# A change to a kernel

A Trainium2 kernel in Tile. Each change is traced through the code before it is run; then its result is given, and at the end why.

## The inputs

From the reference program:

~~~python
D_MODEL = 2048
BATCH = 1
SEQ = 256
DEPTH = 2
GRID_W = 64
HEAD_DIM = 128
MIX_WIDTH = D_MODEL
EPS = 1e-6
A_WIDTH = MIX_WIDTH // 2
A_GROUPS = 8
A_GROUP_DIM = A_WIDTH // A_GROUPS
CHUNK = 128
B_WIDTH = MIX_WIDTH - A_WIDTH
HYENA_ORDER = 2
HYENA_EMB = 33
HYENA_BANDS = (HYENA_EMB - 1) // 2
HYENA_FFN = 64
HYENA_TARGET = 1e-2
HYENA_FAST = 0.3
HYENA_SLOW = 1.5
AB_IN = 2 * A_WIDTH + (HYENA_ORDER + 1) * B_WIDTH
C_WIDTH = MIX_WIDTH // 2
C_HEADS = C_WIDTH // HEAD_DIM
NA_KH = 8
NA_KW = 16
D_WIDTH = MIX_WIDTH - C_WIDTH
D_HEADS = 8
D_HALF = D_WIDTH // (2 * D_HEADS)
Q_BLOCK = 128
ROPE_THETA = 10000.0
CD_IN = 3 * C_WIDTH + 3 * D_WIDTH
D_FF = 256 * ((8 * D_MODEL // 3 + 255) // 256)
N_EVEN = (DEPTH + 1) // 2
N_ODD = DEPTH // 2
kernel_name = 'hybrid_gmlp_hyena_natten_diffattn_encoder'
_first_inputs = setup_inputs
~~~

The reference program's inputs, by name, type and shape:

~~~text
x: float32 [1, 256, 2048]
norm_mix: float32 [2, 2048]
norm_ffn: float32 [2, 2048]
w_out: float32 [2, 2048, 2048]
ffn_up: float32 [2, 2048, 11264]
ffn_conv_w: float32 [2, 3, 11264]
ffn_conv_b: float32 [2, 11264]
ffn_down: float32 [2, 5632, 2048]
final_norm: float32 [2048]
ab_w_in: float32 [1, 2048, 5120]
a_vnorm: float32 [1, 1024]
a_ws: float32 [1, 8, 128, 128]
a_bs: float32 [1, 8, 128]
b_conv_w: float32 [1, 3, 3072]
b_conv_b: float32 [1, 3072]
b_filt_w1: float32 [1, 33, 64]
b_filt_b1: float32 [1, 64]
b_filt_w2: float32 [1, 64, 64]
b_filt_b2: float32 [1, 64]
b_filt_w3: float32 [1, 64, 4096]
b_filt_freq: float32 [1, 2, 64]
b_skip: float32 [1, 2, 1024]
cd_w_in: float32 [1, 2048, 6144]
c_rpb: float32 [1, 8, 15, 31]
d_lambda: float32 [1, 4, 64]
d_subln: float32 [1, 128]
~~~

## The kernel

This version passes the check below.

~~~python
import math
from collections import deque
from contextlib import ExitStack
import numpy as np
import concourse.bass as bass
import concourse.tile as tile
from concourse import mybir
from concourse.masks import make_identity
from concourse._compat import with_exitstack
F32 = mybir.dt.float32
BF16 = mybir.dt.bfloat16
F32R = mybir.dt.float32r
AF = mybir.ActivationFunctionType
ALU = mybir.AluOpType
AX = mybir.AxisListType
PSUM = bass.MemoryType.PSUM
P = 128
T = 256
NT = 2
D = 2048
NB = 512
KT = D // P
FF = 5632
EPS = 1e-6
AW = 1024
HALF = 512
MAGIC = 12582912.0
TWO_PI = 2.0 * math.pi
C1 = 6.28125
C2 = float(np.float32(TWO_PI - C1) - np.float32(0))
C2 = float((np.float32(C2).view(np.int32) & np.int32(-4096)).view(np.float32))
C3 = TWO_PI - C1 - C2
PI_LIM = 3.1415925
LAM_INIT = 0.8 - 0.6 * math.exp(-0.3 * 1)
FFN_HALVES = [(0, 6), (6, 11)]
OUT_PARTS = [(0, 12), (12, 4)]
N_RAW = 4
N_SPLIT = 4
CK = 2
LEAD_DMA = 6
LEAD_SPLIT = 2
LC_WAIT = 4
WARM = 16
X_AFTER = 5
TAIL = 3
def bc(ap, pos, n):
    u = ap.unsqueeze(pos)
    shape = list(u.shape)
    shape[pos] = n
    return u.to_broadcast(shape)
@with_exitstack
def trunk(ctx: ExitStack, tc: tile.TileContext, A, out, dbg=None):
    nc = tc.nc
    ACT, DVE, PE, POOL = nc.scalar, nc.vector, nc.tensor, nc.gpsimd
    cp = ctx.enter_context(tc.tile_pool(name="cp", bufs=1))
    wp = ctx.enter_context(tc.tile_pool(name="wp", bufs=1))
    ep = ctx.enter_context(tc.tile_pool(name="ep", bufs=1))
    ps = ctx.enter_context(tc.tile_pool(name="ps", bufs=1, space=PSUM))
    uid = [0]
    def nm(s):
        uid[0] += 1
        return f"{s}{uid[0]}"
    def acc_tile():
        return ps.tile([P, NB], F32, tag="acc", name=nm("acc"), bufs=4)
    def tp_tile():
        return ps.tile([P, NB], F32, tag="tp", name=nm("tp"), bufs=4)
    def dump(key, ap):
        if dbg is not None and key in dbg:
            nc.gpsimd.dma_start(dbg[key], ap)
    chunks = []
    def plan(w, k0, nk, c0):
        for k in range(k0, k0 + nk, CK):
            chunks.append((w, k, c0))
    def plan_block(w, c0):
        plan(w, 0, KT, c0)
    w_in = [A["ab_w_in"], A["cd_w_in"]]
    IN0 = [AW, AW + NB, 0, NB]
    for h in range(2):
        IN0 += [2048 + s * 1024 + h * HALF for s in range(3)]
    IN1 = []
    for base in (0, 3072):
        for g in range(2):
            IN1 += [base + s * 1024 + g * NB for s in (2, 0, 1)]
    for layer, cols in enumerate((IN0, IN1)):
        for c0 in cols:
            plan_block(w_in[layer], c0)
        for k0, nk in OUT_PARTS:
            for n in range(4):
                plan(A["w_out"][layer], k0, nk, n * NB)
        for b0, b1 in FFN_HALVES:
            for b in range(b0, b1):
                plan_block(A["ffn_up"][layer], b * NB)
                plan_block(A["ffn_up"][layer], FF + b * NB)
            for n in range(4):
                plan(A["ffn_down"][layer], 4 * b0, 4 * (b1 - b0), n * NB)
    raws, splits = {}, {}
    st = {"dma": 0, "split": 0, "use": 0}
    def issue_dma(i):
        w, k, c0 = chunks[i]
        r = wp.tile([P, CK, NB], F32, tag="raw", name=nm("raw"), bufs=N_RAW)
        for c in range(CK if i == 0 else 1):
            cs = slice(c, c + 1 if i == 0 else CK)
            nc.sync.dma_start(r[:, cs], w[k // CK, c0 // NB][:, cs])
        raws[i] = r
        if X_AFTER <= i < X_AFTER + 4:
            load_x(i - X_AFTER)
    def issue_split(i):
        r = raws.pop(i)
        pool, kind, bufs = (wp, "", N_SPLIT) if i < len(chunks) - TAIL else (st["fin"], "x", TAIL)
        wh = pool.tile([P, CK, NB], F32R, tag="wh" + kind, name=nm("wh"), bufs=bufs)
        wl = pool.tile([P, CK, NB], F32R, tag="wl" + kind, name=nm("wl"), bufs=bufs)
        for c in range(CK if i == 0 else 1):
            cs = slice(c, c + 1 if i == 0 else CK)
            cpy = ACT.copy(wh[:, cs], r[:, cs])
            if i < 2:
                tc.keep_in_program_order(cpy)
            DVE.tensor_tensor(wl[:, cs], r[:, cs], wh[:, cs].bitcast(F32), ALU.subtract)
        splits[i] = (wh, wl)
    def feed(i):
        with tc.high_priority():
            while st["dma"] < min(len(chunks), i + LEAD_DMA):
                issue_dma(st["dma"])
                st["dma"] += 1
            while st["split"] < min(len(chunks), i + LEAD_SPLIT):
                issue_split(st["split"])
                st["split"] += 1
    soon, later = deque(), deque()
    BLOCKED = object()
    def step(q):
        for task in list(q):
            try:
                if next(task) is not BLOCKED:
                    return True
            except StopIteration:
                q.remove(task)
                return True
        return False
    def between():
        for _ in range(len(soon)):
            step(soon)
        if later:
            step(later)
    def settle():
        while soon or later:
            between()
    def gemm(xs, w, k0, c0, first_done=None):
        accs = [acc_tile() for _ in range(NT)]
        n = len(xs)
        held = []
        def products(j, wh, wl, t):
            ts_ = slice(t * P, (t + 1) * P)
            for q in range(CK):
                xh, xl = xs[j + q]()
                first, last = j + q == 0, j + q == n - 1
                PE.matmul(accs[t], lhsT=xh[:, ts_], rhs=wh[:, q], start=first, stop=False)
                PE.matmul(accs[t], lhsT=xh[:, ts_], rhs=wl[:, q], start=False, stop=False)
                mm = PE.matmul(accs[t], lhsT=xl[:, ts_], rhs=wh[:, q], start=False, stop=last)
            return mm
        for j in range(0, n, CK):
            i = st["use"]
            st["use"] += 1
            feed(i)
            assert chunks[i][1:] == (k0 + j, c0), (chunks[i], k0, j, c0)
            wh, wl = splits.pop(i)
            mm = products(j, wh, wl, 0)
            if i >= len(chunks) - TAIL:
                held.append((j, wh, wl))
                continue
            mm = products(j, wh, wl, 1)
            with tc.issue_after(mm.ins):
                if j + CK < n:
                    between()
                elif later:
                    step(later)
        if held:
            first_done(accs[0])
            for h in held:
                products(*h, 1)
        return accs
    class Parts:
        def __init__(self, h, l):
            self.h, self.l, self.done = h, l, set()
        def tile(self, k):
            def get():
                assert k in self.done, k
                return self.h[:, k], self.l[:, k]
            return get
        def tiles(self, n):
            return [self.tile(k) for k in range(n)]
        def wrote(self, k, n=1):
            self.done.update(range(k, k + n))
    def mm3(o, ah, al, bh, bl, start, stop):
        PE.matmul(o, lhsT=ah, rhs=bh, start=start, stop=False)
        PE.matmul(o, lhsT=ah, rhs=bl, start=False, stop=False)
        PE.matmul(o, lhsT=al, rhs=bh, start=False, stop=stop)
    def split_to(hi, lo, src):
        ACT.copy(hi, src)
        DVE.tensor_tensor(lo, src, hi.bitcast(F32), ALU.subtract)
    x_sb = cp.tile([P, NT, D], F32, tag="x", name="x_sb")
    def load_x(n):
        nc.sync.dma_start(
            x_sb[:, :, n * NB:(n + 1) * NB],
            A["x"][:, n * NB:(n + 1) * NB].rearrange("(t p) c -> p t c", p=P))
    gains = cp.tile([P, 4, KT], F32, tag="gains", name="gains")
    ident = cp.tile([P, P], F32, tag="ident", name="ident")
    make_identity(nc, ident)
    nhalf = cp.tile([P, 16], F32, tag="nhalf", name="nhalf")
    POOL.memset(nhalf, -0.5)
    ones = cp.tile([P, 1], F32, tag="ones", name="ones")
    POOL.memset(ones, 1.0)
    hth = cp.tile([P, KT, T], F32R, tag="hth", name="hth")
    htl = cp.tile([P, KT, T], F32R, tag="htl", name="htl")
    def rsqrt_to(dst, ssq, n, width):
        m = ep.tile([P, width], F32, tag="rsq", name=nm("rsq"), bufs=2)
        DVE.tensor_scalar(m, ssq, 1.0 / n, EPS, op0=ALU.mult, op1=ALU.add)
        return POOL.tensor_tensor(dst, m, nhalf[:, :width], ALU.pow)
    def e_tile():
        return ep.tile([P, NB], F32, tag="e", name=nm("e"), bufs=3)
    def junk_tile():
        return ep.tile([P, NB], BF16, tag="junk", name=nm("junk"), bufs=1)
    def split_x(n, xt, ks):
        for k in ks:
            kt = 4 * n + k
            g = gains[:, 0, kt:kt + 1]
            hi = ACT.activation(hth[:, kt], xt[:, k], AF.Copy, scale=g)
            if n == 0:
                tc.keep_in_program_order(hi)
            DVE.scalar_tensor_tensor(htl[:, kt], xt[:, k], g, hth[:, kt].bitcast(F32),
                                     op0=ALU.mult, op1=ALU.subtract)
            n0.h.wrote(kt)
        return hi
    class Norm:
        def __init__(self, gi):
            self.gi = gi
            self.ss = ep.tile([P, NT, 4], F32, tag="ss", name=nm("ss"), bufs=2)
            self.h = Parts(hth, htl)
        def squares(self, n, ts=range(NT)):
            for t in ts:
                ACT.activation(junk_tile(), x_sb[:, t, n * NB:(n + 1) * NB], AF.Square,
                               accum_out=self.ss[:, t, n:n + 1])
        def turn(self, n):
            for j in range(2):
                tp = tp_tile().rearrange("p (k t) -> p k t", k=2)
                tp = [tp[:, 0], tp[:, 1]]
                for q in range(2):
                    kt = 4 * n + 2 * j + q
                    for t in range(NT):
                        PE.transpose(tp[q][:, t * P:(t + 1) * P],
                                     x_sb[:, t, kt * P:(kt + 1) * P], ident)
                for q in range(2):
                    kt = 4 * n + 2 * j + q
                    g = gains[:, self.gi, kt:kt + 1]
                    ACT.activation(hth[:, kt], tp[q], AF.Copy, scale=g)
                    DVE.scalar_tensor_tensor(htl[:, kt], tp[q], g, hth[:, kt].bitcast(F32),
                                             op0=ALU.mult, op1=ALU.subtract)
                    self.h.wrote(kt)
        def turn_soon(self, n):
            def run():
                self.turn(n)
                yield
            soon.append(run())
        def finish(self):
            s = ep.tile([P, NT], F32, tag="ssum", name=nm("ssum"), bufs=2)
            DVE.tensor_reduce(s, self.ss, AX.X, ALU.add)
            self.rs = ep.tile([P, NT], F32, tag="rs", name=nm("rs"), bufs=2)
            return rsqrt_to(self.rs, s, D, NT)
    def add_residual(accs, n, ts=range(NT)):
        for t in ts:
            xs = x_sb[:, t, n * NB:(n + 1) * NB]
            DVE.tensor_tensor(xs, accs[t], xs, ALU.add)
    def evac(accs, rs):
        es = []
        for t in range(NT):
            e = e_tile()
            ACT.activation(e, accs[t], AF.Copy, scale=rs[:, t:t + 1])
            es.append(e)
        return es
    def transposed(es):
        tps = []
        for j in range(2):
            tp = tp_tile().rearrange("p (k t) -> p k t", k=2)
            for q in range(2):
                f = 2 * j + q
                for t in range(NT):
                    PE.transpose(tp[:, q, t * P:(t + 1) * P], es[t][:, f * P:(f + 1) * P], ident)
            tps.append(tp)
        return tps
    def dwconv(es, cw, base, dst):
        tps = transposed(es)
        for f in range(4):
            tp = tps[f // 2][:, f % 2]
            w = cw[:, base + f]
            d = dst[:, f]
            ACT.activation(d, tp, AF.Identity, bias=w[:, 3:4], scale=w[:, 1:2])
            DVE.scalar_tensor_tensor(d[:, 1:T], tp[:, 0:T - 1], w[:, 0:1], d[:, 1:T],
                                     op0=ALU.mult, op1=ALU.add)
            DVE.scalar_tensor_tensor(d[:, 0:T - 1], tp[:, 1:T], w[:, 2:3], d[:, 0:T - 1],
                                     op0=ALU.mult, op1=ALU.add)
    def mixed(mix, k):
        def get():
            while mix[k // 4] is None or k % 4 not in mix[k // 4].done:
                between()
            return mix[k // 4].tile(k % 4)()
        return get
    def out_proj(layer, mix, norm):
        for part, (k0, nk) in enumerate(OUT_PARTS):
            xs = [mixed(mix, k) for k in range(k0, k0 + nk)]
            for n in range(4):
                accs = gemm(xs, A["w_out"][layer], k0, n * NB)
                add_residual(accs, n)
                if part == 1:
                    norm.squares(n)
                    norm.turn_soon(n)
    def ffn(layer, pre, norm, each, ending=None):
        with tc.tile_pool(name=f"ffn{layer}", bufs=1) as fp:
            g = Parts(fp.tile([P, 24, T], F32R, tag="gth", name=nm("gth")),
                      fp.tile([P, 24, T], F32R, tag="gtl", name=nm("gtl")))
            cw = fp.tile([P, 2 * FF // P, 4], F32, tag="cw", name=nm("cw"))
            nc.gpsimd.dma_start(cw, A["ffn_conv"][layer])
            pair = []
            def glu(es, s, c0, k):
                d = fp.tile([P, 4, T], F32, tag=f"cv{s}", name=nm("cv"), bufs=2)
                dwconv(es, cw, c0 // P, d)
                pair.append(d)
                if s == 0:
                    ACT.activation(d, d, AF.Silu)
                else:
                    gt, vt = pair
                    pair.clear()
                    DVE.tensor_tensor(gt, gt, vt, ALU.mult)
                    split_to(g.h[:, k:k + 4], g.l[:, k:k + 4], gt)
                    g.wrote(k, 4)
                yield
            for part, (b0, b1) in enumerate(FFN_HALVES):
                g.done.clear()
                for b in range(b0, b1):
                    for s in range(2):
                        c0 = s * FF + b * NB
                        accs = gemm(pre.h.tiles(KT), A["ffn_up"][layer], 0, c0)
                        if part == 0 and b == 0 and s == 0:
                            pre.finish()
                        soon.append(glu(evac(accs, pre.rs), s, c0, 4 * (b - b0)))
                for n in range(4):
                    end = ending if part == 1 and n == 3 else None
                    accs = gemm(g.tiles(4 * (b1 - b0)), A["ffn_down"][layer], 4 * b0, n * NB,
                                end and (lambda acc: end([acc], 0)))
                    if end:
                        end(accs, 1)
                        continue
                    add_residual(accs, n)
                    if part == 1:
                        norm.squares(n)
                        each(n)
            settle()
    def layer0(pre, norm):
        with ExitStack() as es_:
            mp = es_.enter_context(tc.tile_pool(name="mix0", bufs=1))
            def mt(shape, tag, dt=F32, bufs=1):
                return mp.tile(shape, dt, tag=tag, name=nm(tag), bufs=bufs)
            def mix_tile(i):
                return Parts(mt([P, 4, T], f"mh{i}", F32R), mt([P, 4, T], f"ml{i}", F32R))
            xt = [mt([P, 4, T], f"m{hl}{i}") for i in range(2) for hl in "hl"]
            with tc.high_priority():
                ACT.dma_start(gains, A["gains"])
                for k in range(2):
                    ACT.dma_start(xt[0][:, 2 * k:2 * k + 2], A["xt"][0, :, 2 * k:2 * k + 2])
                for n in range(1, 4):
                    ACT.dma_start(xt[n], A["xt"][n])
                for _ in range(3):
                    issue_dma(st["dma"])
                    st["dma"] += 1
            begin(xt)
            mix = [None] * 3
            w_in = A["ab_w_in"]
            fsm = mt([P, 4], "fsm")
            w1 = mt([33, 64], "w1")
            w2 = mt([64, P], "w2")
            zt = mt([33, T], "ko")
            fh = mt([P, 4, P], "fh", F32R)
            fl = mt([P, 4, P], "fl", F32R)
            gh = mt([P, 4, T], "gh", F32R)
            gl = mt([P, 4, T], "gl", F32R)
            hcw = mt([P, 24, 4], "hcw")
            skip = mt([P, 2, 8], "skip")
            avg = mt([P, AW], "w")
            wst = mt([P, 8, P], "tm")
            bst = mt([P, 8], "bst")
            def load_constants():
                for tl, key in ((fsm, "filt_small"), (w1, "b_filt_w1"), (w2, "filt_w2"), (zt, "filt_z"),
                                (fh, "dft_f_hi"), (fl, "dft_f_lo"), (wst, "a_wst"), (bst, "a_bst")):
                    nc.gpsimd.dma_start(tl, A[key])
                nc.gpsimd.dma_start(avg, A["a_vnorm"].partition_broadcast(P))
                for tl, key in ((hcw, "hy_conv"), (skip, "hy_skip"), (gh, "dft_g_hi"), (gl, "dft_g_lo")):
                    nc.gpsimd.dma_start(tl, A[key])
            CQ = 256
            hs = mt([P, T], "hs")
            hd = mt([P, T], "hd")
            def filt_mlp():
                for _ in range(5):
                    yield
                h = zt
                for i, w in enumerate((w1, w2)):
                    r = P if i else 64
                    pt = tp_tile()[:r, :T]
                    PE.matmul(pt, lhsT=w, rhs=h, start=True, stop=True)
                    a = mt([r, T], "uv")
                    DVE.tensor_scalar(a, pt, fsm[:r, i:i + 1], fsm[:r, 2 + i:3 + i],
                                      op0=ALU.add, op1=ALU.mult)
                    m = mt([r, T], "zh")
                    DVE.tensor_scalar(m, a, 1.0 / TWO_PI, MAGIC, op0=ALU.mult, op1=ALU.add)
                    DVE.tensor_scalar(m, m, MAGIC, None, op0=ALU.subtract)
                    for c in (C1, C2, C3):
                        DVE.scalar_tensor_tensor(a, m, -c, a, op0=ALU.mult, op1=ALU.add)
                    DVE.tensor_scalar(a, a, PI_LIM, -PI_LIM, op0=ALU.min, op1=ALU.max)
                    h = hs if i else mt([64, T], "zl")
                    ACT.activation(h, a, AF.Sin)
                    yield
                    yield
                DVE.memset(hs[64:, 0:1], 0.0)
                DVE.tensor_scalar(hd[:64], hs[:64], -1.0, None, op0=ALU.mult)
                DVE.tensor_copy(hd[64:], hs[64:])
            def forward(ah, al, per):
                pe, po = (tp_tile().rearrange("p (j c) -> p j c", j=2) for _ in range(2))
                for p, o in ((1, po), (0, pe)):
                    for r in range(2):
                        i = (p, r) if per else (p,)
                        mm3(o[:, r], fh[:, 2 * p + r], fl[:, 2 * p + r],
                            ah[(slice(None),) + i], al[(slice(None),) + i], True, True)
                return pe, po
            def butterfly(pe, po, dst):
                t = mt([P, 2, CQ], "ko")
                ACT.copy(t, po)
                DVE.tensor_tensor(dst[:, 0], pe, t, ALU.add)
                DVE.tensor_tensor(dst[:, 1], pe, t, ALU.subtract)
            def filt_unit(half, order, kq, rn):
                for pc in range(2):
                    c0 = half * HALF + pc * CQ
                    win = mt([P, 2, CQ], "uh")
                    w3 = mt([P, CQ], "ul")
                    with tc.issue_after(gate_op.ins):
                        nc.gpsimd.dma_start(win, A["decay"][:, :, c0:c0 + CQ])
                        nc.gpsimd.dma_start(w3, A["filt_w3"][:, order, c0:c0 + CQ])
                    sd = mt([P, 2, 2, CQ], "uv")
                    sdh = mt([P, 2, 2, CQ], "zh", F32R)
                    sdl = mt([P, 2, 2, CQ], "zl", F32R)
                    ha = mt([P, CQ], "ha")
                    for p in range(2):
                        pt = tp_tile().rearrange("p (j c) -> p j c", j=2)
                        for j, h in enumerate((hs, hd)):
                            PE.matmul(pt[:, j], lhsT=h[:, p * P:(p + 1) * P], rhs=w3,
                                      start=True, stop=True)
                        DVE.tensor_tensor(sd[:, p], pt, bc(win[:, p], 1, 2), ALU.mult)
                        split_to(sdh[:, p], sdl[:, p], sd[:, p])
                        ab = mt([P, 2, CQ], "ko")
                        ACT.activation(ab, sd[:, p], AF.Abs)
                        DVE.tensor_tensor(ab[:, 0] if p else ha, ab[:, 0], ab[:, 1], ALU.max)
                    DVE.tensor_tensor(ha, ha, ab[:, 0], ALU.add)
                    yield
                    yield
                    pe, po = forward(sdh, sdl, True)
                    butterfly(pe, po, kq[pc])
                    pn = tp_tile()
                    for q in range(2):
                        PE.matmul(pn[:, q:q + 1], lhsT=ha[:, q * P:(q + 1) * P], rhs=ones,
                                  start=True, stop=True)
                    nrm = mt([P, 2], "nrm")
                    DVE.tensor_scalar(nrm, pn[:, :2], 256.0, None, op0=ALU.mult)
                    DVE.reciprocal(rn[:, 2 * pc:2 * pc + 2], nrm)
                    yield
            def long_conv(half, order, u, kq, rn, dst):
                def back(pc, wh, wl):
                    py = tp_tile().rearrange("p (q s) -> p q s", q=2)
                    for q in range(2):
                        cs = slice(q * P, (q + 1) * P)
                        for i, r in ((0, 0), (1, 0), (0, 1), (1, 1)):
                            mm3(py[:, q], wh[:, i, r, cs], wl[:, i, r, cs],
                                gh[:, 2 * i + r], gl[:, 2 * i + r], i + r == 0, i + r == 2)
                        f = 2 * pc + q
                        ACT.activation(dst[:, f], u[:, f], AF.Copy,
                                       scale=skip[:, order, 4 * half + f:4 * half + f + 1])
                        dv = dst[:, f].rearrange("p (s two) -> p two s", two=2)
                        DVE.scalar_tensor_tensor(dv, py[:, q].rearrange("p (two s) -> p two s", two=2), rn[:, f:f + 1], dv,
                                                 op0=ALU.mult, op1=ALU.add)
                for pc in range(2):
                    uh = mt([P, 2, CQ], "uh", F32R)
                    ul = mt([P, 2, CQ], "ul", F32R)
                    tu = tp_tile().rearrange("p (j c) -> p j c", j=2)
                    for q in range(2):
                        uv_ = u[:, 2 * pc + q].rearrange("p (s two) -> p two s", two=2)
                        for p in range(2):
                            PE.transpose(tu[:, p, q * P:(q + 1) * P], uv_[:, p], ident)
                    split_to(uh, ul, tu)
                    yield
                    pe, po = forward(uh, ul, False)
                    uv = mt([P, 2, 2, CQ], "uv")
                    butterfly(pe, po, uv)
                    k = kq[pc]
                    w = mt([P, 2, 2, CQ], "w")
                    tm = mt([P, 2, 2, CQ], "tm")
                    DVE.tensor_tensor(tm, k, uv, ALU.mult)
                    DVE.tensor_tensor(w[:, :, 0], tm[:, :, 0], tm[:, :, 1], ALU.add)
                    DVE.tensor_tensor(tm[:, :, 0], k[:, :, 0], uv[:, :, 1], ALU.mult)
                    DVE.tensor_tensor(tm[:, :, 1], k[:, :, 1], uv[:, :, 0], ALU.mult)
                    DVE.tensor_tensor(w[:, :, 1], tm[:, :, 0], tm[:, :, 1], ALU.subtract)
                    wh = mt([P, 2, 2, CQ], "zh", F32R)
                    wl = mt([P, 2, 2, CQ], "zl", F32R)
                    split_to(wh, wl, w)
                    for _ in range(LC_WAIT):
                        yield
                    back(pc, wh, wl)
                    yield
            def spatial(n, gu, gv):
                for j in range(2):
                    sp = tp_tile().rearrange("p (g t c) -> p g t c", g=2, t=2)
                    for q in range(2):
                        g = 2 * j + q
                        PE.matmul(sp[:, q], lhsT=wst[:, 4 * n + g],
                                  rhs=gv[:, :, g * P:(g + 1) * P], start=True, stop=True)
                        us = gu[:, :, g * P:(g + 1) * P]
                        DVE.scalar_tensor_tensor(us, sp[:, q], bst[:, 4 * n + g:4 * n + g + 1], us,
                                                 op0=ALU.add, op1=ALU.mult)
                yield
                yield
                for j, tp in enumerate(transposed([gu[:, t] for t in range(NT)])):
                    if mix[n] is None:
                        mix[n] = mix_tile(n)
                    split_to(mix[n].h[:, 2 * j:2 * j + 2], mix[n].l[:, 2 * j:2 * j + 2], tp)
                mix[n].wrote(0, 4)
                yield
            kqs, rns = {}, {}
            def filt(half, order, tags):
                kq = [mt([P, 2, 2, CQ], tg) for tg in tags]
                rn = mt([P, 4], f"rn{half}{order}")
                kqs[half, order], rns[half, order] = kq, rn
                yield from filt_unit(half, order, kq, rn)
            gate = mt([P, 1], "gate")
            gate_op = POOL.tensor_copy(gate, xt[3][:, 3, T - 1:])
            with tc.issue_after(gate_op.ins):
                load_constants()
            later.append(filt_mlp())
            later.append(filt(0, 0, ("ka0", "ka1")))
            later.append(filt(0, 1, ("kb0", "kb1")))
            later.append(filt(1, 0, ("mh3", "ml3")))
            gvs = []
            ssv = mt([P, NT, 2], "ssv")
            for n in range(2):
                accs = gemm(pre.h.tiles(KT), w_in, 0, AW + n * NB)
                if n == 0:
                    pre.finish()
                gv = mt([P, NT, NB], ("cx0", "cx1")[n])
                for t in range(NT):
                    ACT.activation(gv[:, t], accs[t], AF.Gelu, scale=pre.rs[:, t:t + 1])
                    ACT.activation(junk_tile(), gv[:, t], AF.Square, accum_out=ssv[:, t, n:n + 1])
                gvs.append(gv)
            sv = mt([P, NT], "sv")
            DVE.tensor_reduce(sv, ssv, AX.X, ALU.add)
            rsv = mt([P, NT], "rsv")
            rsqrt_to(rsv, sv, AW, NT)
            for n in range(2):
                for t in range(NT):
                    DVE.scalar_tensor_tensor(gvs[n][:, t], gvs[n][:, t], rsv[:, t:t + 1],
                                             avg[:, n * NB:(n + 1) * NB],
                                             op0=ALU.mult, op1=ALU.mult)
            for n in range(2):
                accs = gemm(pre.h.tiles(KT), w_in, 0, n * NB)
                gu = mt([P, NT, NB], "cx2")
                for t in range(NT):
                    ACT.activation(gu[:, t], accs[t], AF.Gelu, scale=pre.rs[:, t:t + 1])
                later.appendleft(spatial(n, gu, gvs[n]))
            mix.append(None)
            def conv_task(es, s, half, cx):
                d = mt([P, 4, T], f"cx{s}")
                dwconv(es, hcw, s * 8 + half * 4, d)
                cx[("u", 0) if s == 0 else s] = d
                yield
            def filt_late(half, order, tags):
                while (0, 0) not in convolved:
                    yield BLOCKED
                yield from filt(half, order, tags)
            def order_task(half, order, cx):
                while ("u", order) not in cx:
                    yield BLOCKED
                u = cx["u", order]
                yield from long_conv(half, order, u, kqs[half, order], rns[half, order], u)
                convolved.add((half, order))
                while order + 1 not in cx:
                    yield BLOCKED
                d = cx[order + 1]
                DVE.tensor_tensor(d, d, u, ALU.mult)
                if order == 0:
                    cx["u", 1] = d
                else:
                    m = mix[2 + half] = mix_tile(2 + half)
                    split_to(m.h, m.l, d)
                    m.wrote(0, 4)
                yield
            cxs = [{}, {}]
            convolved = set()
            later.append(order_task(0, 0, cxs[0]))
            later.append(filt_late(1, 1, ("ka0", "ka1")))
            later.append(order_task(0, 1, cxs[0]))
            later.append(order_task(1, 0, cxs[1]))
            later.append(order_task(1, 1, cxs[1]))
            for half in range(2):
                for s in range(3):
                    accs = gemm(pre.h.tiles(KT), w_in, 0, 2048 + s * 1024 + half * HALF)
                    soon.append(conv_task(evac(accs, pre.rs), s, half, cxs[half]))
            out_proj(0, mix, norm)
    def layer1(pre, norm):
        with ExitStack() as es_:
            mp = es_.enter_context(tc.tile_pool(name="mix1", bufs=1))
            def mt(shape, tag, dt=F32, bufs=1):
                return mp.tile(shape, dt, tag=tag, name=nm(tag), bufs=bufs)
            mix = [Parts(mt([P, 4, T], f"mh{i}", F32R), mt([P, 4, T], f"ml{i}", F32R))
                   for i in range(4)]
            w_in = A["cd_w_in"]
            rope = mt([P, NT, 2, 64], "rope")
            nc.gpsimd.dma_start(rope, A["rope"])
            sub = mt([P, 1], "sub")
            nc.gpsimd.dma_start(sub, A["d_subln"].rearrange("(p o) -> p o", o=1))
            subs = mt([P, 1], "subs")
            DVE.tensor_scalar(subs, sub, 1.0 - LAM_INIT, None, op0=ALU.mult)
            lp = mt([P, 2, 2, 64], "lp")
            nc.gpsimd.dma_start(lp, A["d_lambda"].partition_broadcast(P))
            lpr = mt([P, 2, 64], "lpr")
            DVE.tensor_tensor(lpr, lp[:, :, 0], lp[:, :, 1], ALU.mult)
            le = mt([P, 2], "le")
            DVE.tensor_reduce(le, lpr, AX.X, ALU.add)
            ACT.activation(le, le, AF.Exp)
            lam = mt([P, 1], "lam")
            DVE.tensor_tensor(lam, le[:, 0:1], le[:, 1:2], ALU.subtract)
            DVE.tensor_scalar(lam, lam, LAM_INIT, None, op0=ALU.add)
            def pv_split(src):
                tp = tp_tile().rearrange("p (k t) -> p k t", k=2)
                for kt in range(2):
                    for t in range(NT):
                        PE.transpose(tp[:, kt, t * P:(t + 1) * P],
                                     src[:, t, kt * P:(kt + 1) * P], ident)
                ph = mt([P, 2, T], "ph", F32R)
                pl = mt([P, 2, T], "pl", F32R)
                split_to(ph, pl, tp)
                return ph, pl
            def split_v(accs):
                vh = mt([P, NT, NB], "vh", F32R, 2)
                vl = mt([P, NT, NB], "vl", F32R, 2)
                for t in range(NT):
                    ACT.activation(vh[:, t], accs[t], AF.Copy, scale=pre.rs[:, t:t + 1])
                    DVE.scalar_tensor_tensor(vl[:, t], accs[t], pre.rs[:, t:t + 1],
                                             vh[:, t].bitcast(F32), op0=ALU.mult, op1=ALU.subtract)
                return vh, vl
            def turn_qk(es, name, dst, rotary):
                th = mt([P, 4, T], name + "h", F32R)
                tl = mt([P, 4, T], name + "l", F32R)
                if rotary:
                    rot = []
                    for t, e in enumerate(es):
                        ev = e.rearrange("p (m two d) -> p m two d", two=2, d=32)
                        a = mt([P, 8, 2, 32], "ra", F32, 2)
                        b = mt([P, 8, 2, 32], "rb")
                        cos = rope[:, t, 0].rearrange("p (two d) -> p two d", two=2)
                        sin = rope[:, t, 1].rearrange("p (two d) -> p two d", two=2)
                        DVE.tensor_tensor(a, ev, bc(cos, 1, 8), ALU.mult)
                        for i in range(2):
                            DVE.tensor_tensor(b[:, :, i], ev[:, :, 1 - i], bc(sin[:, i], 1, 8), ALU.mult)
                        DVE.tensor_tensor(a, a, b, ALU.add)
                        rot.append(a.rearrange("p m two d -> p (m two d)"))
                    es = rot
                dst[name] = None
                if rotary:
                    yield
                    yield
                    yield
                for j, tp in enumerate(transposed(es)):
                    split_to(th[:, 2 * j:2 * j + 2], tl[:, 2 * j:2 * j + 2], tp)
                dst[name] = th, tl
                yield
            def load_bias(head):
                bias = mt([P, NT, 4, 64], "bias", F32, 2)
                for r in range(4):
                    nc.gpsimd.dma_start(bias[(r % 2) * 64:(r % 2) * 64 + 64, r // 2],
                                        A["rpb_band"][head, :, 3 - r:7 - r])
                return bias.rearrange("p t r c -> p t (r c)")
            sc_c = float(np.float32(128.0 ** -0.5))
            sc_d = float(np.float32(64.0 ** -0.5))
            def heads(first, second, third):
                a, b = {}, {}
                for h in range(5):
                    if h < 4:
                        a[h] = first(h)
                    yield
                    if h:
                        third(h - 1, b.pop(h - 1))
                    yield
                    if h < 4:
                        yield
                        b[h] = second(a.pop(h))
                        yield
            def na_heads(g, dst):
                while dst.get("k") is None:
                    yield BLOCKED
                (qh, ql), (kh, kl), (vh, vl) = dst["q"], dst["k"], dst["v"]
                def weights(hh):
                    bias = load_bias(4 * g + hh)
                    sc = tp_tile().rearrange("p (t k) -> p t k", t=2)
                    for t in range(NT):
                        ts_ = slice(t * P, (t + 1) * P)
                        mm3(sc[:, t], qh[:, hh, ts_], ql[:, hh, ts_], kh[:, hh], kl[:, hh], True, True)
                    s_sb = mt([P, NT, T], "s0", F32, 2)
                    DVE.scalar_tensor_tensor(s_sb, sc, sc_c, bias, op0=ALU.mult, op1=ALU.add)
                    nmx = mt([P, NT], "nmx", F32, 2)
                    DVE.tensor_reduce(nmx, s_sb, AX.X, ALU.max, negate=True)
                    sm = mt([P, NT], "sm", F32, 2)
                    for t in range(NT):
                        ACT.activation(s_sb[:, t], s_sb[:, t], AF.Exp, bias=nmx[:, t:t + 1],
                                       accum_out=sm[:, t:t + 1])
                    rc = mt([P, NT], "rc", F32, 2)
                    DVE.reciprocal(rc, sm)
                    for t in range(NT):
                        DVE.tensor_scalar(s_sb[:, t], s_sb[:, t], rc[:, t:t + 1], None, op0=ALU.mult)
                    return s_sb
                def values(hh, pp):
                    ph, pl = pp
                    ov = tp_tile()[:, :T]
                    for kt in range(2):
                        hs_ = slice(hh * P, (hh + 1) * P)
                        mm3(ov, vh[:, kt, hs_], vl[:, kt, hs_], ph[:, kt], pl[:, kt], kt == 0, kt == 1)
                    split_to(mix[g].h[:, hh], mix[g].l[:, hh], ov)
                    mix[g].wrote(hh)
                yield from heads(weights, pv_split, values)
            def da_heads(g, dst):
                while dst.get("k") is None:
                    yield BLOCKED
                (qh, ql), (kh, kl), (vh, vl) = dst["q"], dst["k"], dst["v"]
                ob = mt([P, NT, 4, P], "ob")
                def weights(hh):
                    es, rcs = [], []
                    for m in range(2):
                        rws = slice(64 * m, 64 * m + 64)
                        sc = tp_tile().rearrange("p (t k) -> p t k", t=2)
                        for t in range(NT):
                            ts_ = slice(t * P, (t + 1) * P)
                            mm3(sc[:, t], qh[rws, hh, ts_], ql[rws, hh, ts_],
                                kh[rws, hh], kl[rws, hh], True, True)
                        nmx = mt([P, NT], "nmx", F32, 2)
                        DVE.tensor_reduce(nmx, sc, AX.X, ALU.max, negate=True)
                        nms = mt([P, NT], "nms", F32, 2)
                        DVE.tensor_scalar(nms, nmx, sc_d, None, op0=ALU.mult)
                        sm = mt([P, NT], "sm", F32, 2)
                        e = mt([P, NT, T], f"s{m}", F32, 2)
                        for t in range(NT):
                            ACT.activation(e[:, t], sc[:, t], AF.Exp, bias=nms[:, t:t + 1], scale=sc_d,
                                           accum_out=sm[:, t:t + 1])
                        rc = mt([P, NT], f"rc{m}", F32, 2)
                        DVE.reciprocal(rc, sm)
                        es.append(e)
                        rcs.append(rc)
                    DVE.tensor_scalar(rcs[1], rcs[1], lam, None, op0=ALU.mult)
                    for t in range(NT):
                        DVE.tensor_scalar(es[1][:, t], es[1][:, t], rcs[1][:, t:t + 1], None, op0=ALU.mult)
                        DVE.scalar_tensor_tensor(es[0][:, t], es[0][:, t], rcs[0][:, t:t + 1], es[1][:, t],
                                                 op0=ALU.mult, op1=ALU.subtract)
                    return es[0]
                def values(hh, pp):
                    ph, pl = pp
                    ov = tp_tile().rearrange("p (t q d) -> p t q d", t=2, q=2)[:, :, 0]
                    for t in range(NT):
                        ts_ = slice(t * P, (t + 1) * P)
                        for kt in range(2):
                            hs_ = slice(hh * P, (hh + 1) * P)
                            mm3(ov[:, t], ph[:, kt, ts_], pl[:, kt, ts_], vh[:, kt, hs_], vl[:, kt, hs_],
                                kt == 0, kt == 1)
                    ACT.copy(ob[:, :, hh], ov)
                yield from heads(weights, pv_split, values)
                so = mt([P, NT, 4], "so")
                for t in range(NT):
                    for hh in range(4):
                        ACT.activation(junk_tile()[:, :P], ob[:, t, hh], AF.Square,
                                       accum_out=so[:, t, hh:hh + 1])
                ro = mt([P, NT, 4], "ro")
                rsqrt_to(ro.rearrange("p t h -> p (t h)"), so.rearrange("p t h -> p (t h)"), P, 8)
                for t in range(NT):
                    for hh in range(4):
                        DVE.tensor_scalar(ob[:, t, hh], ob[:, t, hh], ro[:, t, hh:hh + 1], None, op0=ALU.mult)
                yield
                yield
                yield
                m = mix[2 + g]
                for j, tp in enumerate(transposed([ob[:, t].rearrange("p h d -> p (h d)") for t in range(NT)])):
                    k = 2 * j
                    ACT.activation(m.h[:, k:k + 2], tp, AF.Copy, scale=subs)
                    DVE.scalar_tensor_tensor(m.l[:, k:k + 2], tp, subs, m.h[:, k:k + 2].bitcast(F32),
                                             op0=ALU.mult, op1=ALU.subtract)
                m.wrote(0, 4)
                yield
            for base, mixer in ((0, na_heads), (3072, da_heads)):
                for g in range(2):
                    dst = {}
                    for s, name in ((2, "v"), (0, "q"), (1, "k")):
                        accs = gemm(pre.h.tiles(KT), w_in, 0, base + s * 1024 + g * NB)
                        if base == 0 and g == 0 and name == "v":
                            pre.finish()
                        if name == "v":
                            dst["v"] = split_v(accs)
                        else:
                            soon.append(turn_qk(evac(accs, pre.rs), name, dst, base > 0))
                    later.append(mixer(g, dst))
            out_proj(1, mix, norm)
    n0, n1, n2, n3, n4 = Norm(0), Norm(1), Norm(2), Norm(3), Norm(None)
    def begin(xt):
        ACT.copy(nhalf[:, 8:], nhalf[:, :8])
        warm = tp_tile()
        for _ in range(WARM):
            PE.transpose(warm[:, :P], ident, ident)
        split_x(0, xt[0], [0])
        issue_split(st["split"])
        st["split"] += 1
        split_x(0, xt[0], [1])
        issue_split(st["split"])
        st["split"] += 1
        split_x(0, xt[0], [2, 3])
        def run():
            for n in range(1, 4):
                last = split_x(n, xt[n], range(4))
                yield
            with tc.issue_after(last.ins):
                for n in range(4):
                    n0.squares(n)
        soon.append(run())
    layer0(n0, n1)
    dump("x1", x_sb)
    ffn(0, n1, n2, n2.turn_soon)
    dump("x2", x_sb)
    layer1(n2, n3)
    dump("x3", x_sb)
    fin = ctx.enter_context(tc.tile_pool(name="fin", bufs=1))
    st["fin"] = fin
    fg = fin.tile([P, D], F32, tag="fg", name="fg")
    nc.gpsimd.dma_start(fg, A["final_norm"].partition_broadcast(P))
    def gained(n):
        for t in range(NT):
            xs = x_sb[:, t, n * NB:(n + 1) * NB]
            DVE.tensor_tensor(xs, xs, fg[:, n * NB:(n + 1) * NB], ALU.mult)
    def ending(accs, t):
        add_residual(accs, 3, [t])
        n4.squares(3, [t])
        s = fin.tile([P, 1], F32, tag="s", name=nm("s"), bufs=2)
        DVE.tensor_reduce(s, n4.ss[:, t], AX.X, ALU.add)
        rs = fin.tile([P, 1], F32, tag="frs", name=nm("frs"), bufs=2)
        rsqrt_to(rs, s, D, 1)
        for n in (3, 0, 1, 2):
            xs = x_sb[:, t, n * NB:(n + 1) * NB]
            if n == 3:
                DVE.scalar_tensor_tensor(xs, xs, rs, fg[:, n * NB:(n + 1) * NB],
                                         op0=ALU.mult, op1=ALU.mult)
            elif n == 0:
                ACT.activation(xs, xs, AF.Copy, scale=rs)
            else:
                DVE.tensor_scalar(xs, xs, rs, None, op0=ALU.mult)
            q = nc.scalar if n == 0 else nc.sync
            q.dma_start(out[t * P:(t + 1) * P, n * NB:(n + 1) * NB], xs)
    ffn(1, n3, n4, gained, ending)
def _round12(a):
    b = a.astype(np.float32).view(np.uint32).astype(np.uint64)
    b = b + 0x7FF + ((b >> 12) & 1)
    return (b & 0xFFFFF000).astype(np.uint32).view(np.float32)
def _constants():
    f4 = np.float32
    c = {}
    f = np.arange(128) + 0.5
    s = np.arange(128)
    ff = np.empty((P, 4, P))
    gg = np.empty((P, 4, 2, P))
    for p in range(2):
        ang = np.pi * np.outer(2 * s + p, f) / 256.0
        for r, fn in enumerate((np.cos, np.sin)):
            ff[:, 2 * p + r] = fn(ang)
            gg[:, r, p] = fn(ang).T
            gg[:, 2 + r, p] = (1 - 2 * p) * fn(ang).T
    for key, m in (("dft_f", ff), ("dft_g", gg.reshape(P, 4, T))):
        hi = _round12(m.astype(f4))
        c[key + "_hi"] = hi
        c[key + "_lo"] = _round12((m - hi).astype(f4))
    order = np.concatenate([np.arange(0, T, 2), np.arange(1, T, 2)])
    t = (np.arange(T, dtype=f4) / f4(T - 1)).astype(f4)
    w = (f4(2.0 * math.pi) * np.arange(T, dtype=f4) / f4(T)).astype(f4)
    st = np.arange(15, dtype=f4) / f4(15)
    bands = np.append(f4(1e-4) * (f4(1) - st) + f4(15) * st, f4(15)).astype(f4)
    wb = (w[:, None] * bands[None]).astype(f4)
    z = np.concatenate([t[:, None], np.cos(wb), -np.sin(wb)], axis=1).astype(f4)
    c["filt_z"] = np.ascontiguousarray(z[order].T)
    mx, mn = math.log(1e-2) / 0.3, math.log(1e-2) / 1.5
    st = np.arange(1023, dtype=f4) / f4(1023)
    deltas = np.abs(np.append(f4(mn) * (f4(1) - st) + f4(mx) * st, f4(mx)).astype(f4))
    dec = np.exp(-t[:, None] * deltas).astype(f4)
    c["decay"] = np.ascontiguousarray(dec[order].reshape(2, P, 1024).transpose(1, 0, 2))
    inv = (f4(1) / (f4(10000.0) ** (np.arange(32, dtype=f4) * f4(2.0) / f4(64)))).astype(f4)
    ang = (np.arange(T, dtype=f4)[:, None] * inv[None]).astype(f4)
    co, si = np.cos(ang).astype(f4), np.sin(ang).astype(f4)
    rope = np.stack([np.concatenate([co, co], 1), np.concatenate([-si, si], 1)], 1)
    c["rope"] = np.ascontiguousarray(rope.reshape(2, P, 2, 64).transpose(1, 0, 2, 3))
    return c
def _arrays(inp):
    i = {k: np.asarray(v) for k, v in inp.items()}
    a = _constants()
    def col(v):
        return v.reshape(-1, P).T
    a["x"] = i["x"][0]
    a["xt"] = i["x"][0].T.reshape(4, 4, P, T).transpose(0, 2, 1, 3)
    a["gains"] = np.stack([col(i["norm_mix"][0]), col(i["norm_ffn"][0]),
                           col(i["norm_mix"][1]), col(i["norm_ffn"][1])], 1)
    def tiles(w):
        lead, (k, n) = w.shape[:-2], w.shape[-2:]
        w = w.reshape(*lead, k // (CK * P), CK, P, n // NB, NB)
        j = len(lead)
        return w.transpose(*range(j), j, j + 3, j + 2, j + 1, j + 4)
    for key in ("w_out", "ffn_up", "ffn_down"):
        a[key] = tiles(i[key])
    for key in ("ab_w_in", "cd_w_in"):
        a[key] = tiles(i[key][0])
    a["final_norm"] = i["final_norm"]
    def conv(w, b):
        return np.concatenate([w, b[None]], 0).reshape(4, -1, P).transpose(2, 1, 0)
    a["ffn_conv"] = np.stack([conv(i["ffn_conv_w"][l], i["ffn_conv_b"][l]) for l in range(2)])
    a["hy_conv"] = conv(i["b_conv_w"][0], i["b_conv_b"][0])
    a["hy_skip"] = i["b_skip"][0].reshape(2, 8, P).transpose(2, 0, 1)
    small = np.stack([i["b_filt_b1"][0], i["b_filt_b2"][0],
                      i["b_filt_freq"][0, 0], i["b_filt_freq"][0, 1]], 1)
    a["filt_small"] = np.concatenate([small, small], 0)
    a["b_filt_w1"] = i["b_filt_w1"][0]
    w2 = i["b_filt_w2"][0]
    a["filt_w2"] = np.concatenate([w2, w2], 1)
    a["filt_w3"] = i["b_filt_w3"][0].reshape(64, 2, 2, 1024).transpose(2, 0, 1, 3).reshape(P, 2, 1024)
    a["a_vnorm"] = i["a_vnorm"][0]
    a["a_wst"] = i["a_ws"][0].transpose(2, 0, 1)
    a["a_bst"] = i["a_bs"][0].T
    a["rpb_band"] = np.full((8, 64, 7, 64), -1e30, np.float32)
    for c in range(64):
        c0 = min(max(c - 8, 0), 64 - 16)
        a["rpb_band"][:, c, :, c0:c0 + 16] = i["c_rpb"][0][:, 4:11, c0 - c + 15:c0 - c + 31]
    a["d_lambda"] = i["d_lambda"][0].reshape(2, 2, 64)
    a["d_subln"] = i["d_subln"][0]
    return {k: np.ascontiguousarray(v) for k, v in a.items()}
def kernel(**inputs):
    import concourse.bacc as bacc
    from concourse.bass_utils import run_bass_kernel_spmd
    nc = bacc.Bacc("TRN2", target_bir_lowering=False, num_devices=1)
    host = _arrays(inputs)
    arrays, aps = {}, {}
    for k, v in host.items():
        arrays[f"in_{k}"] = v
        aps[k] = nc.dram_tensor(f"in_{k}", v.shape, mybir.dt.from_np(v.dtype), kind="ExternalInput").ap()
    o = nc.dram_tensor("out_0", (T, D), F32, kind="ExternalOutput").ap()
    with tile.TileContext(nc) as tc:
        trunk(tc, aps, o)
    r = run_bass_kernel_spmd(nc, [arrays], core_ids=[0])
    return r.results[0]["out_0"].reshape(1, T, D)
~~~

## The check

Each version is built for the chip and then run in the instruction-level simulator with its race detector on. The run must end, and the outputs must be finite and agree with the reference within bounds. A version can fail by a data race, a semaphore race, a deadlock, NaN or inf, wrong values, a read of memory that it has not written, or a refusal by the build. The simulator fills memory that was never written with NaN and refuses most reads of bytes that still belong to an earlier tile. Tile gives a tile its slot at its first write; tiles of one tag take their slots in the order in which the code first writes them, while other ready work may be reordered; a deadlock over slots is found when the kernel is built. The race detector takes semaphore waits and drains, with what follows from them, as order. Queue order serves between TensorE's matmuls and transposes, except in the row-tile case below; on another engine it does not order a compute instruction's write after an earlier compute instruction's read, whatever the distance. It also counts as data races, when nothing orders them, two engines on one PSUM bank and 32-partition quadrant, reads included; two matmuls from different row tiles of one tiling mode into one bank and quadrant; and two Pool instructions in which different Q7 cores both read or both write the same 16 partitions, the cores being counted from each operand's start partition. A wait on an engine's compute instruction covers its earlier compute instructions. Most reads of SBUF or PSUM bytes last written under another tensor's name are refused, padding included.

## Change 1, to the kernel above

~~~diff
--- before.py
+++ after.py
@@ -41,7 +41,8 @@
 LEAD_SPLIT = 2
 LC_WAIT = 4
 WARM = 16
-X_AFTER = 5
+XT_AFTER = {2: 1, 4: 2, 6: 3}
+X_AFTER = {7: 0, 9: 1, 11: 2, 12: 3}
 TAIL = 3
 def bc(ap, pos, n):
     u = ap.unsqueeze(pos)
@@ -102,8 +103,10 @@
             cs = slice(c, c + 1 if i == 0 else CK)
             nc.sync.dma_start(r[:, cs], w[k // CK, c0 // NB][:, cs])
         raws[i] = r
-        if X_AFTER <= i < X_AFTER + 4:
-            load_x(i - X_AFTER)
+        if i in XT_AFTER:
+            nc.sync.dma_start(st["xt"][XT_AFTER[i]], A["xt"][XT_AFTER[i]])
+        if i in X_AFTER:
+            load_x(X_AFTER[i])
     def issue_split(i):
         r = raws.pop(i)
         pool, kind, bufs = (wp, "", N_SPLIT) if i < len(chunks) - TAIL else (st["fin"], "x", TAIL)
@@ -364,9 +367,8 @@
                 ACT.dma_start(gains, A["gains"])
                 for k in range(2):
                     ACT.dma_start(xt[0][:, 2 * k:2 * k + 2], A["xt"][0, :, 2 * k:2 * k + 2])
-                for n in range(1, 4):
-                    ACT.dma_start(xt[n], A["xt"][n])
-                for _ in range(3):
+                st["xt"] = xt
+                for _ in range(5):
                     issue_dma(st["dma"])
                     st["dma"] += 1
             begin(xt)
@@ -534,7 +536,7 @@
                 kqs[half, order], rns[half, order] = kq, rn
                 yield from filt_unit(half, order, kq, rn)
             gate = mt([P, 1], "gate")
-            gate_op = POOL.tensor_copy(gate, xt[3][:, 3, T - 1:])
+            gate_op = POOL.tensor_copy(gate, xt[2][:, 3, T - 1:])
             with tc.issue_after(gate_op.ins):
                 load_constants()
             later.append(filt_mlp())
@@ -543,15 +545,18 @@
             later.append(filt(1, 0, ("mh3", "ml3")))
             gvs = []
             ssv = mt([P, NT, 2], "ssv")
-            for n in range(2):
-                accs = gemm(pre.h.tiles(KT), w_in, 0, AW + n * NB)
-                if n == 0:
-                    pre.finish()
+            def gelu_v(accs, n):
                 gv = mt([P, NT, NB], ("cx0", "cx1")[n])
                 for t in range(NT):
                     ACT.activation(gv[:, t], accs[t], AF.Gelu, scale=pre.rs[:, t:t + 1])
                     ACT.activation(junk_tile(), gv[:, t], AF.Square, accum_out=ssv[:, t, n:n + 1])
                 gvs.append(gv)
+                yield
+            for n in range(2):
+                accs = gemm(pre.h.tiles(KT), w_in, 0, AW + n * NB)
+                soon.append(gelu_v(accs, n))
+            while soon:
+                between()
             sv = mt([P, NT], "sv")
             DVE.tensor_reduce(sv, ssv, AX.X, ALU.add)
             rsv = mt([P, NT], "rsv")
@@ -820,11 +825,14 @@
         split_x(0, xt[0], [2, 3])
         def run():
             for n in range(1, 4):
-                last = split_x(n, xt[n], range(4))
-                yield
-            with tc.issue_after(last.ins):
-                for n in range(4):
-                    n0.squares(n)
+                split_x(n, xt[n], range(4))
+                yield
+            for n, wait in enumerate((3, 1, 3, 1)):
+                for _ in range(wait):
+                    yield
+                n0.squares(n)
+            n0.finish()
+            yield
         soon.append(run())
     layer0(n0, n1)
     dump("x1", x_sb)
~~~

### Trace

1. The diff, in order.
- Constants: `X_AFTER` becomes a map {7:0, 9:1, 11:2, 12:3}, and `XT_AFTER` {2:1, 4:2, 6:3} is new.
- `issue_dma`: loads of `xt[1..3]` (tags ml0, mh1, ml1) move to the sync queue behind chunks 2, 4, 6. `load_x` follows chunks 7, 9, 11, 12.
- Prelude: the ACT-queue `xt` loop is gone, `st["xt"]` is set, and five chunks are issued instead of three (tag raw, 4 slots).
- `gate_op` reads `xt[2]`.
- `gelu_v` becomes a generator on `soon`. `pre.finish()` is removed from layer0, and a drain loop is added.
- `run()`: the squares are spread out, then `n0.finish()`. The `issue_after(last.ins)` edge goes.

2. Is `xt[n]` written before its first read in trace order? The prelude issues i=0..4: xt1 goes out after chunk 2 and xt2 after chunk 4. `st["xt"] = xt` stands before the loop. `feed(0)` issues up to i=5. `feed(1)` issues i=6 and with it xt3. The reads: `between()` after chunk 0 runs `split_x(1)`, after chunk 1 `split_x(2)`, after chunk 2 `split_x(3)`. Each follows its load. `gate_op` is traced after `begin(xt)`, when xt2 is already loaded; with the old `xt[3]` it would have preceded the load, so that edit is needed. Shapes are those of the old calls.

3. Can the fifth raw tile deadlock? Chunk 4's DMA first-writes a fifth raw tile on 4 slots, so it needs chunk 0's slot. That slot is released by `ACT.copy` and the DVE subtract of split 0, traced later in `begin`. Split 0 reads raw 0 and writes wh slot 0 of 4, and neither depends on chunk 4. In the old steady state, `feed(1)` issued chunk 6 while 2..5 were open, before split 2 was traced. So a DMA traced ahead of its releaser on this tag is a pattern whose dependencies resolve; here too the graph has no cycle.

4. What of `tc.keep_in_program_order(cpy)` on chunks 0 and 1? Its body is not printed. If it ordered the copy behind every earlier instruction on all engines, chunk 4's DMA would precede copy 0 and wait on it. Read as order on the instruction's own engine, ACT holds only `gains`, the two `xt[0]` halves and the `nhalf` copy ahead, and none needs a raw slot. The unseen helper leaves residual risk but shows no fault in printed lines.

5. Sync queue chain, run by hand: 0, 1, 2, xt1, 3, 4, xt2, 5, 6, xt3, 7, x0. Chunk 4 needs split 0, chunk 5 split 1, chunk 6 split 2, chunk 7 split 3. Splits 0..3 fill the four wh/wl slots without any matmul. So xt3 waits on nothing that reads xt3. Split 4 needs chunk 0's matmuls, which need hth 0,1 from `xt[0]`. Chunk 6's matmuls need hth 12,13 from xt3, whose chain ends at split 2. Chunk 12's DMA (before x3) needs split 8, whose wh slot needs chunk 4's matmuls on hth 8,9 from xt2. No loop closes.

6. Are the squares traced after `load_x`? `feed(i)` issues up to i+5, so x0 comes at `feed(2)`, x1 at `feed(4)`, x2 at `feed(6)`, x3 at `feed(7)`. Steps of `run`: 1..3 at chunks 0..2 do the splits. Steps 4, 5, 6 at chunks 3, 4, 5 yield. Step 7 at chunk 6 does squares(0). At chunk 7 j+CK equals 16, so only `later` steps. Then `gelu_v(accs, 0)` is appended and `len(soon)` is 2. Since `step` always takes the first unblocked task, `run` gets two steps per `between()`. Chunk 8: squares(1), then one yield. Chunk 9: a yield, then squares(2). Chunk 10: squares(3) with `n0.finish()`, then StopIteration. Every quarter of `x_sb` is loaded before it is squared, and all of `ss` is filled before the reduce.

7. Could `gelu_v(0)` read `pre.rs` before `finish()` creates it? It stands second in the deque, and `run` is never BLOCKED and leaves at chunk 10. The gelu runs at chunk 11. It is removed at chunk 12. `gelu_v(1)` is appended after the second gemm, and `while soon` drains it in two `between()` calls. Hence `ssv` and `gvs` are complete, in order 0, 1, before `DVE.tensor_reduce(sv, ssv, ...)`. `finish` is called once for n0, as before.

8. PSUM: tag acc has 4 banks. Gemm 0's two stay open until chunk 11 while gemm 1 uses the other two. Gemm 2 first-writes its accumulators after both gelus are traced, and those depend on `x_sb`, `ss`, `nhalf` and the matmuls of gemms 0 and 1. Even behind chunk 12's DMA, which needs chunk 4's matmuls, from gemm 0, x3 does not wait on gemm 2. The banks close exactly at four.

9. Extra `later` steps: two more in the drain. At most they advance `filt_mlp` or a `filt`. The constants of `load_constants` are traced after `gate_op`, before any step. The order tasks and `spatial` are not queued yet. The tags they rotate (among them uv, zh, zl, ko, uh, ul, ha and nrm) are separate from cx0/cx1, and `avg` on tag w is reused only by `long_conv`, traced after its last read. These pairs keep their trace order.

10. Removed orders: the `issue_after(last.ins)` edge only shaped ACT order; the squares' data come from `x_sb` through Tile's tracking. junk has one slot, and its tiles are written in trace order: squares, then gelu. The Pool `ALU.pow` in `finish` sees `nhalf` written by the memset. Moving the xt loads from ACT to sync keeps them plain HWDGE copies, so no engine restriction arises. Tile supplies the semaphores, and the Trainium skill's DMA page makes the full completion count the ordering for a reader.

11. Weighing: arithmetic is unchanged and no buffer grows. The riskiest new access is the fifth raw DMA ahead of split 0, closed by split 0 depending only on raw 0 and a free wh slot. Next is `pre.rs`, closed by `run` leaving the deque before `gelu_v`. The forecast is that the version passes, with small doubt from the unprinted ordering helper.

Verdict before the run: it passes the check (chance of passing: 86 in 100).

### Result

The version passed the check. It also gave the right result on a Trainium2 chip.

## Why change 1 passed

A near version read memory that it had not written, or went out of bounds:

~~~text
RuntimeError: Attempt to read data for sbuf tensor ml19_91 (id: 21) accessed memory that's uninitialized
~~~

From that version to this one:

~~~diff
--- before.py
+++ after.py
@@ -537,5 +537,5 @@
                 yield from filt_unit(half, order, kq, rn)
             gate = mt([P, 1], "gate")
-            gate_op = POOL.tensor_copy(gate, xt[3][:, 3, T - 1:])
+            gate_op = POOL.tensor_copy(gate, xt[2][:, 3, T - 1:])
             with tc.issue_after(gate_op.ins):
                 load_constants()
~~~

The easiest place to break was a consumer traced ahead of its load. Moving the `xt` loads into `issue_dma` makes their place depend on the chunk index. With `XT_AFTER = {2: 1, 4: 2, 6: 3}` and a prelude of `for _ in range(5)`, chunks 0 to 4 bring only `xt[1]` and `xt[2]`. Chunk 6, and `xt[3]` with it, is issued by `feed(1)`, after `begin(xt)` and after the gate copy is traced.

The line that keeps this right is `gate_op = POOL.tensor_copy(gate, xt[2][:, 3, T - 1:])`, whose source is already loaded at that point. The near version kept `xt[3]` there, and its run stopped with uninitialized memory read in `ml19_91`. `xt` is built in the order mh0, ml0, mh1, ml1, so tag ml1 is `xt[3]`. The message names the tensor but not the reader. The one differing line makes the gate copy the reader.

The deciding rule comes from the checker's statement: a version can fail by a read of memory that it has not written. Tile's notes say dependencies are tracked per instruction through tile access history, so a load traced later cannot serve an earlier read. The other `xt[3]` reader, `split_x(3, ...)`, runs in `between()` after chunk 2, behind `feed(1)`. `pre.rs` is likewise made at chunk 10, before `gelu_v` uses it at chunk 11.

The trace in hindsight. Step 2 decided it. It placed `xt[3]`'s load in `feed(1)` and said that the old gate source "would have preceded the load", which is the near version's failure. The recounts of steps 6 and 7 hold: squares at chunks 6, 8, 9 and 10, the first gelu at 11, and two drain passes.

Step 4 is false in "ACT holds only `gains`, the two `xt[0]` halves and the `nhalf` copy ahead". `split_x(0, xt[0], [0])` also puts an activation ahead of chunk 0's two copies, and chunk 1's copy has those copies and the next activation ahead too. None of them takes a raw slot, so the conclusion stands. The step also rested on the unprinted body of `keep_in_program_order`. The pass settles that doubt and the doubt about the fifth raw tile for this build.

To carry over. When loads move from a prelude into an index-driven issue routine, find for every reader, small gate copies included, the call that traces its load, and confirm that this call comes before the reader in trace order.
